# A change to a kernel

A Trainium2 kernel in raw Bass. Each change is traced through the code before it is run; then its result is given, and at the end why.

## The inputs

From the reference program:

~~~python
D_MODEL = 1024
BATCH = 1
SEQ = 256
DEPTH = 2
N_MIXERS = 2
N_LAYERS_A = (DEPTH + 1) // 2
N_LAYERS_B = DEPTH // 2
A_HEADS = 4
A_QK_DIM = D_MODEL // (2 * A_HEADS)
A_V_DIM = D_MODEL // A_HEADS
A_CHUNK = 128
A_HQ = A_HEADS * A_QK_DIM
A_HV = A_HEADS * A_V_DIM
A_IN_COLS = 2 * A_HQ + 2 * A_HV + 2 * A_HEADS
B_HEADS = 8
B_HEAD_DIM = D_MODEL // (2 * B_HEADS)
B_V_DIM = 2 * B_HEAD_DIM
B_ROT_DIM = B_HEAD_DIM // 4
ROPE_THETA = 500000.0
Q_BLOCK = 128
B_IN_COLS = 3 * D_MODEL
N_EXPERTS = 16
N_GROUPS = 4
EXPERTS_PER_GROUP = N_EXPERTS // N_GROUPS
TOP_K = 2
D_EXPERT = 512
MOE_BLOCK = 128
EPS = 1e-6
RW_HEADS = 8
RW_HEAD = 64
RW_DIM = RW_HEADS * RW_HEAD
RW_LORA_W = 64
RW_LORA_A = 64
RW_LORA_G = 128
RW_SPLITS = [RW_DIM, 2 * RW_DIM, 3 * RW_DIM, 3 * RW_DIM + RW_LORA_W,
             3 * RW_DIM + RW_LORA_W + RW_LORA_A]
SG_GROUPS = 4
SG_CHUNK = 128
SG_GROUP_DIM = 128
SG_DIM = SG_GROUPS * SG_GROUP_DIM
AB_IN_DIM = AB_SHIFT_DIM + 2 * SG_DIM
MLA_HEADS = 16
def setup_inputs(seed=0):
    out = dict(first_inputs(seed))
    for name, value in second_inputs(seed + 1).items():
        if name != "x":
            out[name + "_2"] = value
    return out
def setup_inputs(seed=0):
    import zlib
    import numpy as np
    out = dict(_drawn_inputs(seed))
    spreads = {}
    factors = {'a_h_norm': 3.146,
     'b_q_norm': 5.425,
     'b_k_norm': 7.773,
     'b_lam_k1': 2.699,
     'b_lam_k2': 3.351,
     'b_o_norm': 3.678,
     'rw_w2_2': 8.0,
     'rw_a0_2': 2.877,
     'rw_k_k_2': 8.0,
     'rw_k_a_2': 4.887,
     'rw_gn_g_2': 8.0,
     'rw_gn_b_2': 7.707,
     'sg_ln_g_2': 8.0,
     'sg_ln_b_2': 8.0,
     'sg_b_2': 2.749,
     'mla_q_norm_2': 8.0,
     'mla_kv_norm_2': 8.0,
     'moe_b_group_2': 8.0,
     'moe_b_expert_2': 8.0}
    for name, (base, spread) in spreads.items():
        noise = np.random.default_rng([zlib.crc32(name.encode()), seed]).standard_normal(out[name].shape)
        drawn = base * np.exp(spread * noise) if base else spread * noise
        out[name] = jnp.asarray(drawn.astype(out[name].dtype))
    for name, factor in factors.items():
        out[name] = (out[name] * factor).astype(out[name].dtype)
    return out
~~~

## The kernel

This version passes the check below. Parts that the changes do not touch are left out, as marked.

~~~python
from contextlib import ExitStack, contextmanager
import math
import numpy as np
import concourse.bass as bass
from concourse import mybir
F32 = mybir.dt.float32
I32 = mybir.dt.int32
ALU = mybir.AluOpType
ACT = mybir.ActivationFunctionType
AX_X = mybir.AxisListType.X
P = 128
D = 1024
KT = D // P
S = 256
TT = S // P
RING = 6
# ... lines 17 to 28 left out
EPS_COL, LN_EPS_COL, GN_EPS_COL, ONE_COL, WARM_COL = 26, 27, 28, 29, 30
CAP = 64
NARROW = 32
FIXED = 2
# ... lines 33 to 76 left out
    names, at, parts = {}, 0, []
# ... lines 78 to 139 left out
class Chip:
    def __init__(self, nc, t, ctx, cnames):
        self.nc, self.t = nc, t
        def sb(name, shape, dt=F32):
            return ctx.enter_context(nc.sbuf_tensor(name, shape, dt))
        self.ring = sb("ring", [P, RING, SLOT])
        self.X = sb("X", [P, KT, S])
        self.H = sb("H", [P, KT, S])
        self.big = sb("scratch", [P, NBUF * BUF])
        self.B = [self.big[:, i * BUF:(i + 1) * BUF] for i in range(NBUF)]
        self.PS = ctx.enter_context(nc.psum_tensor("PS", [P, 8, BANK], F32))
        self.vec = sb("vec", [P, NVEC])
        self.mod = sb("mod", [P, 96])
        self.small = sb("small", [P, 64])
        self.route = sb("route", [P, 136 + S])
        self.later_in = ctx.enter_context(nc.semaphore("later_in"))
        self.later = 0
        self.left = sb("left", [1, 64], I32)
        self.act_rows = sb("act_rows", [P, 512])
        self.ada_win = sb("ada_windows", [P, KT, 63])
        self.ada_ones = sb("ada_ones", [P, 63])
        self.ident = sb("ident", [P, P])
        self.ones = sb("ones", [P, P])
        self.ones64 = sb("ones64", [P, P])
        self.consts = t["consts"]
        self.cnames = cnames
        self.slot_loaded = [ctx.enter_context(nc.semaphore(f"slot_loaded{i}")) for i in range(RING)]
        self.slot_free = [ctx.enter_context(nc.semaphore(f"slot_free{i}")) for i in range(RING)]
        self.plan = []
        self.used = 0
# ... lines 170 to 175 stand in the diff
        at, _ = VCOL[name]
        return self.vec[:, at + j:at + j + w]
    def const(self, name):
        at, w = self.cnames[name]
        return self.consts[:, at:at + w]
    def row(self, name, j=0, w=None):
        at, ww = RCOL[name]
        w = ww if w is None else w
        return self.t["rows"][0:1, at + j:at + j + w].to_broadcast([P, w])
    def unit(self, u):
        _, a, b = self.plan[u].shape
        return self.ring[:, u % RING, 0:a * b].rearrange("p (a b) -> p a b", b=b)
    def loaded(self, eng, u):
        eng.wait_ge(self.slot_loaded[u % RING], 16 * (u // RING + 1))
    def freed(self, u):
        return self.slot_free[u % RING]
    def load(self, sp, v):
        if v >= len(self.plan) or v in self.dynamic:
            return
        if v >= RING:
            sp.wait_ge(self.slot_free[v % RING], v // RING)
        sp.dma_start(self.unit(v), self.plan[v]).then_inc(self.slot_loaded[v % RING], 16)
    def spare(self, i):
        x, at = self.spare_plan[self.spare_used][i]
# ... lines 200 to 205 left out
    def catch_up(self, sp, most=RING):
        for v in self.pending[:most]:
            self.load(sp, v)
        self.pending = self.pending[most:]
    def refill(self, sp, u0, n):
        for u in range(u0, u0 + n):
            self.load(sp, u + RING)
def w_units(w, widths=None):
    k, n = w.shape
    v = w.rearrange("(k p) n -> p k n", p=P)
    out, at = [], 0
    widths = widths or [min(SLOT // (k // P), n)] * (n // min(SLOT // (k // P), n))
    for b in widths:
        out.append(v[:, :, at:at + b])
        at += b
# ... lines 221 to 227 stand in the diff
    for i, (u, _, _, _) in enumerate(tiles):
        if u is not None:
            last_of[u] = i
    with stage(nc, tag, "chain summed evicted late_evicted aside reply landed") as (
            block, chain, summed, evicted, late_evicted, aside, reply, landed):
        @block.sync
        def _(sp):
# ... lines 235 to 241 stand in the diff
            if i in late:
                eng.wait_ge(late_evicted, sum(j in late for j in range(i + 1)))
            else:
                eng.wait_ge(evicted, sum(j not in late for j in range(i + 1)))
        @block.tensor
        def _(pe):
            seen = -1
            for i, (u, pairs, M, N) in enumerate(tiles):
# ... lines 250 to 264 left out
                last.then_inc(summed, 1)
            if tensor_end:
                tensor_end(pe, aside, reply)
        def evictions(eng):
            link = linker(eng, chain)
            for i, (u, _, M, N) in enumerate(tiles):
# ... lines 271 to 279 left out
                evict(eng, i, C.PS[0:M, i % nb, 0:N]).then_inc(evicted, 1)
# ... lines 281 to 290 left out
        if late or vector:
            @block.vector
            def _(dve):
# ... lines 294 to 296 left out
                for i in sorted(late):
                    dve.wait_ge(summed, i + 1)
                    late_evict(link, i, C.PS[0:tiles[i][2], i % nb, 0:tiles[i][3]]).then_inc(late_evicted, 1)
# ... lines 300 to 302 left out
def cm_tiles(C, u, x, cols=None, m=P, kt=KT, at=0):
    w = C.unit(C.used + u)
    cols = cols or w.shape[2] - at
    return [(u, [(w[:, k, at + j * m:at + (j + 1) * m], x[:, k, :]) for k in range(kt)], m, S)
            for j in range(cols // m)]
def tm_tiles(C, u, x, kt=KT, cols=slice(None)):
    w = C.unit(C.used + u)
# ... lines 310 to 316 stand in the diff
    x = src if center is None else v(center)
    gb = min(2, groups)
    banks = groups // gb
    by_root = floor is not None
    step = 2
    steps = per * gb // step
    with stage(nc, tag, "chain made mean_sum centered squared square_sum logged root scaled landed normed logits") as (
# ... lines 324 to 326 left out
        if loads or ahead or C.pending:
            @block.sync
            def _(sp):
                for dst, s in loads:
                    sp.dma_start(dst, s).then_inc(landed, 16)
# ... lines 332 to 334 left out
                if loads:
                    sp.wait_ge(landed, 16 * len(loads))
        @block.vector
        def _(dve):
            link = linker(dve, chain)
            if before is not None:
                for j in range(groups * per):
                    before(j).then_inc(made, 1)
                dve.wait_ge(made, groups * per)
# ... lines 344 to 369 left out
        def _(act):
            for b in range(banks):
                for i in range(steps):
# ... lines 373 to 375 left out
                    elif before is not None:
                        act.wait_ge(made, j + step)
                    nc.scalar.activation(sq[:, j:j + step, :], x[:, j:j + step, :], ACT.Square).then_inc(squared, 1)
            if by_root:
                warm(C, ACT.Sqrt)
            for b in range(banks):
                o, total = out[:, b * gb:b * gb + gb, :], sums[:, b * gb:b * gb + gb, :]
                act.wait_ge(square_sum, b + 1)
                bias = {} if eps is None else dict(bias=C.small[:, eps:eps + 1])
                nc.scalar.activation(o, total, ACT.Sqrt if by_root else ACT.Ln, scale=1.0 / n, **bias).then_inc(
                    root if by_root else logged, 1)
            if not by_root:
                for b in range(banks):
                    o = out[:, b * gb:b * gb + gb, :]
                    act.wait_ge(logged, b + 1)
                    nc.scalar.activation(o, o, ACT.Exp, scale=-0.5).then_inc(root, 1)
            if affine is not None:
                dst, _, bias = affine
# ... lines 394 to 399 stand in the diff
                act.wait_ge(logits, 1)
                nc.scalar.copy(router.sums(C), C.PS[:, LOGIT_BANK, 0:S])
        @block.tensor
        def _(pe):
            if center is not None:
                for b in range(banks):
                    for g in range(b * gb, b * gb + gb):
                        for j in range(per):
                            if before is not None:
                                pe.wait_ge(made, g * per + j + 1)
# ... lines 410 to 412 left out
            for b in range(banks):
                for g in range(b * gb, b * gb + gb):
                    for j in range(per):
                        tile = g * per + j
                        if tile % step == 0:
                            pe.wait_ge(squared, tile // step + 1)
# ... lines 419 to 424 stand in the diff
                w = P // router.groups
                for k in range(KT):
                    g = k % router.groups
                    pe.wait_ge(normed, k + 1)
                    last = nc.tensor.matmul(C.PS[w * g:w * g + w, LOGIT_BANK, 0:S], router.weights(C, k, w), affine[0][:, k, :],
                                            start=(k == g), stop=(k + router.groups >= KT))
                last.then_inc(logits, 1)
LOGIT_BANK = 6
class Router:
    def __init__(self, outputs, groups, scores=None):
        self.outputs, self.groups, self.scores = outputs, groups, scores
    def weights(self, C, k, w):
        return C.B[8][:, k * self.outputs:k * self.outputs + w]
    def bias(self, C):
# ... lines 439 to 443 left out
def modulated_norm(C, tag, gain, shift, scale, loads=(), before=None, ahead=(), router=None):
# ... lines 445 to 447 left out
    def setup(link):
# ... lines 449 to 452 left out
def layer_norm(C, tag, src, g, b, loads=(), before=None, ahead=(), router=None):
# ... lines 454 to 456 left out
def ada_unit(C, pe, at, u, last_u=23):
# ... lines 458 to 469 left out
        last = C.nc.vector.tensor_scalar(acc, w[:, k, :], c, None, ALU.mult) if k == 0 else \
# ... lines 471 to 476 left out
        last = C.nc.tensor.matmul(C.PS[:, bank, at + j:at + j + 1], fold[:, j * P:(j + 1) * P], C.ones[:, 0:1],
                                  start=True, stop=True)
# ... lines 479 to 483 left out
def begin(C):
    nc, t = C.nc, C.t
    rows = C.B[8][:, 512:1024]
    gain, shift, scale = C.v("norm1", 0, 8), C.mod[:, 0:8], C.mod[:, 8:16]
# ... lines 488 to 568 left out
def add_residual(C, gate):
    def evict(dve, i, ps):
        return C.nc.vector.scalar_tensor_tensor(C.X[:, i, :], ps, gate[:, i:i + 1], C.X[:, i, :], ALU.mult, ALU.add)
    return evict
def add_alpha(C, dst):
    def evict(dve, i, ps):
        return C.nc.vector.scalar_tensor_tensor(dst[:, i, :], C.X[:, i, :], ALPHA, ps, ALU.mult, ALU.add)
    return evict
FILL_BANKS = (6, 7)
class Filler:
    def __init__(self, C, tiles, slots):
        self.C, self.tiles, self.slots = C, tiles, slots
        self.at = self.slot = self.seen = 0
    def place(self, t):
        return self.C.PS[:, FILL_BANKS[t % 2], 0:S]
    def fill(self, pe, made, taken):
        self.slot += 1
        upto = KT * len(self.tiles) * self.slot // self.slots
        while self.at < upto:
            t, k = divmod(self.at, KT)
            u, pairs, _ = self.tiles[t]
            if k == 0:
                if t == 0 or u != self.tiles[t - 1][0]:
                    self.C.loaded(pe, u)
                if t >= 2:
                    pe.wait_ge(taken, t - 1)
            last = self.C.nc.tensor.matmul(self.place(t), *pairs[k], start=(k == 0), stop=(k == KT - 1))
            if k == KT - 1:
                last.then_inc(made, 1)
            self.at += 1
    def made_in(self, slot):
        return len(self.tiles) * slot // self.slots
    def take(self, dve, made, taken, upto):
        while self.seen < upto:
            t = self.seen
            dve.wait_ge(made, t + 1)
            u, _, dst = self.tiles[t]
            if t + 1 == len(self.tiles) or self.tiles[t + 1][0] != u:
                dve.sem_inc(self.C.freed(u), 1)
            self.C.nc.vector.tensor_copy(dst, self.place(t)).then_inc(taken, 1)
            self.seen += 1
def attention(C, tag, items, scale, causal, maps, scores, values, combine, buf, mask, fill=()):
# ... lines 611 to 614 left out
    E = [buf[:, i * W:(i + 1) * W].rearrange("p (m k) -> p m k", m=maps) for i in range(4)]
    at = 4 * W
# ... lines 617 to 622 left out
    ahead = len(first)
    bank = lambda i, w0, w1: C.PS[:, first[i % ahead]:first[i % ahead] + maps, w0:w1]
    filler = Filler(C, fill, 3 * n)
    units = sorted({u for u, _, _ in fill})
    with stage(nc, tag, "chain scored limit expd probs transposed probs_T pv_done out fill_made fill_taken") as (
# ... lines 628 to 711 left out
        def _(act):
            for i in range(n + 4):
# ... lines 714 to 720 left out
                if i >= 4:
# ... lines 722 to 724 left out
                    _, M, _ = values(h, 0)[0]
# ... lines 726 to 728 left out
                if i < n:
                    act.wait_ge(limit, i + 1)
                    if i >= 4:
                        act.wait_ge(transposed, i - 3)
                    for m in range(maps):
                        last = nc.scalar.activation(E[i % 4][:, m, 0:nks[i] * P], C.PS[:, first[i % ahead] + m, 0:nks[i] * P],
                                                    ACT.Exp, bias=mx[i % 4][:, m:m + 1], scale=scale,
# ... lines 736 to 741 stand in the diff
    t, misc = C.t, C.B[4]
    gates = t["a_w_in"].rearrange("(k p) n -> p k n", p=P)[:, :, 3072:3080]
    return [(misc[:, 32 * g:32 * g + 32].rearrange("p (k n) -> p k n", n=4), gates[:, :, 4 * g:4 * g + 4]) for g in range(2)] + [
            (misc[:, 64:64 + 512], C.const("sel")), (misc[:, 576:704], C.const("key_le"))]
# ... lines 746 to 748 left out
def mlstm(C):
    nc = C.nc
    Q, K_ = tiles3(C.B[0], 0, 4), tiles3(C.B[0], 4, 4)
    V = C.B[1].rearrange("p (t v) -> p t v", t=TT)
    O = tiles3(C.B[2])
    NUM = tiles3(C.B[3])
# ... lines 755 to 761 left out
    at = [i for i, x in enumerate(ML_UNITS) if x == "w"]
    tiles = cm_tiles(C, at[0], C.H) + cm_tiles(C, at[1], C.H) + tm_tiles(C, at[2], C.H) + tm_tiles(C, at[3], C.H) \
        + cm_tiles(C, at[4], C.H) + cm_tiles(C, at[5], C.H) \
        + [(None, [(misc[:, 4 * k:4 * k + 36], C.H[:, k, :]) for k in range(KT)], 36, S)]
    def evict(act, i, ps):
# ... lines 767 to 780 left out
        for n, at in enumerate(fold_at):
# ... lines 782 to 848 left out
    with stage(nc, "ml_mix", names) as (block, chain, bcast, scored, lowered, expd, weighted, summed, abs_den, divided, gated,
# ... lines 850 to 881 left out
        def _(act):
# ... lines 883 to 905 left out
            for b in range(2):
                act.wait_ge(square_sum, 2 * b + 2)
                nc.scalar.activation(R4[:, 2 * b:2 * b + 2, :], C.PS[:, 2 * b:2 * b + 2, 0:S], ACT.Ln,
                                     bias=C.small[:, EPS_COL:EPS_COL + 1], scale=1.0 / 256).then_inc(logged, 1)
# ... lines 910 to 947 left out
    tiles = cm_tiles(C, 0, NUM) + cm_tiles(C, 1, NUM)
# ... lines 949 to 953 left out
def diff_attention(C):
    nc = C.nc
    Q, K_ = tiles3(C.B[0]), tiles3(C.B[1])
    V = C.B[2].rearrange("p (t v) -> p t v", t=TT)
    O = tiles3(C.B[3])
# ... lines 959 to 964 left out
    at = [i for i, x in enumerate(DA_UNITS) if x == "w"]
    tiles = sum([cm_tiles(C, u, C.H) for u in at[0:4]], []) + tm_tiles(C, at[4], C.H) + tm_tiles(C, at[5], C.H)
# ... lines 967 to 973 left out
        a, tt = divmod(i - 16, 2)
# ... lines 975 to 1005 left out
    for n, (X, gain) in enumerate(((Q, C.v("b_q_norm")), (K_, C.v("b_k_norm")))):
# ... lines 1007 to 1010 left out
    with ExitStack() as held:
        squared, square_sum, logged, root, normed, scaled, turned, roped, folded, added_up = (
            held.enter_context(nc.semaphore(f"da_{n}")) for n in (
# ... lines 1014 to 1055 left out
        def vector_part(dve, link, evicted, aside, reply, landed):
# ... lines 1057 to 1062 left out
            for cs in (range(4), range(4, 8)):
# ... lines 1064 to 1066 left out
                for c in cs:
                    x, gain, _, r = chunks[c]
# ... lines 1069 to 1084 left out
    def post(link, b):
# ... lines 1086 to 1088 left out
    at = [i for i, x in enumerate(DA_OUT_UNITS) if x == "w"]
# ... lines 1090 to 1105 left out
    project(C, "da_out", cm_tiles(C, at[0], O) + cm_tiles(C, at[1], O), len(DA_OUT_UNITS), add_residual(C, C.mod[:, 64:72]),
            on="dve", loads=moe1_loads(C), vector_at={0: fold_one(0), 1: fold_one(1), 3: fold_one(2), 5: fold_one(3), 8: biased},
# ... lines 1108 to 1112 left out
def mla(C):
# ... lines 1114 to 1116 left out
    V = C.B[4].rearrange("p (t v) -> p t v", t=TT)
    CQ, CKV = tiles3(C.B[5], 0, 2), tiles3(C.B[5], 2, 2)
    kpe = C.B[5][:, 4 * S:5 * S]
    R = tiles3(C.B[5], 5, 2)
    O = tiles3(C.B[6])
# ... lines 1122 to 1124 left out
    WQ = C.big[:, 6 * BUF:8 * BUF].rearrange("p (k h c) -> p k h c", k=2, c=P)
    WK = C.B[8][:, 0:1024].rearrange("p (k c) -> p k c", c=P)
    T = C.B[8][:, 1024:2048].rearrange("p (n h t) -> p n h t", n=2, h=2)
    SQ = C.H[:, :, :].rearrange("p j t -> p (j t)")[:, 0:1024]
    u0 = C.used
    tiles = cm_tiles(C, 0, C.X) + [(None, [(WK[:, k, :], C.X[:, k, :]) for k in range(KT)], P, S)]
# ... lines 1131 to 1145 left out
    def evict(act, i, ps):
# ... lines 1147 to 1150 left out
    def post(link, b):
# ... lines 1152 to 1154 left out
    both = tiles3(C.B[5], 0, 4)
    norm(C, "mla_n", both, 2, 2, C.ones[:, :], 256, EPS_COL, SQ, R, post)
    wkv = C.unit(C.used + 1)
    tiles = [(None, [(WQ[:, k, h, :], CQ[:, k, :]) for k in range(2)], P, S) for h in range(16)]
# ... lines 1159 to 1162 left out
    def evict(act, i, ps):
# ... lines 1164 to 1170 left out
        g, tt = divmod(i - 24, 2)
        return nc.scalar.copy(V[:, tt, g * 512:(g + 1) * 512], ps)
    r, turned = slice(64, 96), slice(96, 128)
    def ropes(dve, link, evicted, aside, reply, landed):
# ... lines 1175 to 1181 left out
        for j in range(8):
            dve.wait_ge(evicted, 2 * j + 2)
# ... lines 1184 to 1186 left out
    XK, XV = tiles3(C.B[8]), C.B[5].rearrange("p (t v) -> p t v", t=TT)
    u0 = C.used
    fill = [(u0 + j // 4, [(C.unit(u0 + j // 4)[:, k, j % 4 * P:(j % 4 + 1) * P], C.H[:, k, :]) for k in range(KT)], XK[:, j, :])
            for j in range(KT)]
    fill += [(u0 + 2, [(C.H[:, k, tt * P:(tt + 1) * P], C.unit(u0 + 2)[:, k, a * S:(a + 1) * S]) for k in range(KT)],
              XV[:, tt, a * S:(a + 1) * S]) for tt in range(TT) for a in range(2)]
    attention(C, "mla_att", [(h, qb) for h in range(16) for qb in range(TT)], 96 ** -0.5, True, 1,
              lambda h, mm, qb, nk: [(QS[h // 8][0:96, h % 8, qb * P:(qb + 1) * P], KS[h // 8][0:96, h % 8, 0:nk * P])],
              lambda h, kb: [(V[:, kb, h * 64:(h + 1) * 64], 64, 0)],
              (lambda h, qb: O[64 * (h % 2):64 * (h % 2) + 64, h // 2:h // 2 + 1, qb * P:(qb + 1) * P], None),
              C.B[7], mask, fill)
# ... lines 1198 to 1223 stand in the diff
        mean_sum, centered, squared, square_sum, logged, root, scaled, normed = (
            held.enter_context(nc.semaphore(f"{tag}_ln_{n}")) for n in (
                "mean_sum", "centered", "squared", "square_sum", "logged", "root", "scaled", "normed"))
        def pe_means(pe, aside, reply):
            for j in range(KT):
                last = nc.tensor.matmul(means, C.ones[:, :], src[:, j, :], start=(j == 0), stop=(j == KT - 1))
            last.then_inc(mean_sum, 1)
        def pe_squares(pe, aside, reply):
            for j in range(KT):
                if j % 2 == 0:
                    pe.wait_ge(squared, j // 2 + 1)
                last = nc.tensor.matmul(squares, C.ones[:, :], sq[:, j, :], start=(j == 0), stop=(j == KT - 1))
            last.then_inc(square_sum, 1)
        def dve_norm(dve, link, evicted, aside, reply, landed):
            dve.wait_ge(mean_sum, 1)
            for j in range(0, KT, 2):
                nc.vector.scalar_tensor_tensor(cen[:, j:j + 2, :], means.unsqueeze(1).to_broadcast([P, 2, S]), -1.0 / D,
                                               src[:, j:j + 2, :], ALU.mult, ALU.add).then_inc(centered, 1)
            dve.wait_ge(centered, KT // 2)
            dve.wait_ge(root, 1)
# ... lines 1244 to 1246 left out
        def act_squares(act, aside, evicted):
            for j in range(0, KT, 2):
                act.wait_ge(centered, j // 2 + 1)
                nc.scalar.activation(sq[:, j:j + 2, :], cen[:, j:j + 2, :], ACT.Square).then_inc(squared, 1)
        def act_root(act, aside, evicted):
            act.wait_ge(square_sum, 1)
            nc.scalar.activation(r, squares, ACT.Ln, bias=C.small[:, LN_EPS_COL:LN_EPS_COL + 1], scale=1.0 / D).then_inc(logged, 1)
            act.wait_ge(logged, 1)
            nc.scalar.activation(r, r, ACT.Exp, scale=-0.5).then_inc(root, 1)
        def act_bias(act, aside, evicted):
            for j in range(KT):
                act.wait_ge(scaled, j + 1)
                nc.scalar.activation(C.X[:, j, :], C.X[:, j, :], ACT.Identity, bias=bias[:, j:j + 1]).then_inc(normed, 1)
        def pe_wait(pe, aside, reply):
            pe.wait_ge(normed, KT)
        if made:
# ... lines 1263 to 1275 stand in the diff
        self.E, self.cap = E, CAP
        self.wide = 4 if E == 16 else 3
        self.first_wide = E == 16
        self.htok = C.B[6].rearrange("p (t d) -> p t d", t=TT)
        self.yacc = tiles3(C.B[7])
        b = C.big[:, 8 * BUF:10 * BUF]
        self.xg = b[:, 0:1024].rearrange("p (k c) -> p k c", k=KT)
        self.yg = b[:, 1024:2048]
        self.gT = b[:, 2048:2048 + S]
        self.gT_next = b[:, 3840:3840 + S]
        self.pick = b[:, 2304:2560].rearrange("p (t c) -> p t c", t=TT)
        self.sil = b[:, 2560:3072]
        self.actT = b[:, 3072:3584].rearrange("p (f c) -> p f c", f=4)
        self.actT_narrow = b[:, 3072:3328].rearrange("p (f c) -> p f c", f=4)
        self.pick_w = b[:, 3584:3840].rearrange("p (t c) -> p t c", t=TT)
        self.act = C.act_rows[:, :]
        w = E + 2
        self.rank = C.route[:, 0:2 * w].rearrange("p (t e) -> p t e", t=TT)
        self.gate = C.route[:, 2 * w:4 * w].rearrange("p (t e) -> p t e", t=TT)
        self.iota = C.route[:, 136:136 + S]
        self.left = C.left[0:1, 0:32]
        self.order = C.left[0:1, 32:32 + E - FIXED]
        self.list_row = C.H[:, :, :].rearrange("p k t -> p (k t)")[0:1, :]
        self.count = self.list_row[:, 544:544 + E]
        self.slots = self.list_row[:, 760:760 + E]
        self.ow_gu = C.big[:, 0:8192]
        self.ow_down = C.big[:, 8192:12288].rearrange("p (k n) -> p k n", k=4)
class Leftover:
    def __init__(self, C, M):
        h = C.H[:, :, :].rearrange("p k t -> p (k t)")
        self.htok = M.htok
        self.pick = h[:, 0:128].rearrange("p (t c) -> p t c", t=TT)
        self.pick_w = h[:, 128:384].rearrange("p (t c) -> p t c", t=TT)
        self.gT_next = h[:, 384:640]
        self.xg = h[:, 640:1152].rearrange("p (k c) -> p k c", k=KT)
# ... lines 1311 to 1331 left out
def route(C, tag, M, X, hier, ahead, sources):
    nc = C.nc
    E, G = M.E, 4
    per = E // G
    router = ROUTER2 if hier else ROUTER1
# ... lines 1337 to 1341 left out
    def take(n, w=None):
        at = o[0]
        o[0] += TT * n
        return b[:, at:at + TT * n].rearrange("p (t n) -> p t n", t=TT)
# ... lines 1346 to 1354 left out
    n, u0 = E - FIXED, C.used
# ... lines 1356 to 1359 left out
    with stage(nc, tag, "chain logits sig chosen ranks ex tokens picked weighed gathered ranked placed ordered") as (
# ... lines 1361 to 1372 left out
        def _(pe):
# ... lines 1374 to 1398 left out
            for k in range(KT):
# ... lines 1400 to 1403 left out
                for tt in range(TT):
                    dst = C.PS[:, k // 4, (k % 4) * P:(k % 4 + 1) * P] if M.first_wide else C.PS[:, 0, 64 * k:64 * k + 64]
# ... lines 1406 to 1530 left out
    live, before, key, one, first = (o1(i) for i in range(5))
# ... lines 1532 to 1553 left out
    for tt in range(TT):
# ... lines 1555 to 1566 left out
def gather(C, M, w, done, rows=None):
# ... lines 1568 to 1570 left out
        for tt in range(TT):
            nc.tensor.matmul(C.PS[:, k // 4, (k % 4) * P:(k % 4) * P + w], M.htok[:, tt, k * P:(k + 1) * P],
                             M.pick[:, tt, 0:w], start=(tt == 0), stop=(tt == 1))
    for tt in range(TT):
        last = nc.tensor.transpose(C.PS[0:rows, 3, tt * P:(tt + 1) * P], M.pick_w[:, tt, 0:rows], C.ident[:, :])
    last.then_inc(done, 1)
def take_gathered(C, M, w, done, rows=None):
# ... lines 1578 to 1582 left out
def row_product(C, x, ws, bank, col=slice(None), ks=None):
# ... lines 1584 to 1594 left out
        for tt in range(TT):
            nc.tensor.matmul(C.PS[:, 0, 64 * k:64 * k + 64], M.htok[:, tt, k * P:(k + 1) * P], M.pick[:, tt, 0:64],
                             start=(tt == 0), stop=(tt == 1))
    for tt in range(TT):
        last = nc.tensor.transpose(C.PS[:, 1, tt * P:(tt + 1) * P], M.pick_w[:, tt, :], C.ident[:, :])
# ... lines 1600 to 1646 left out
        last = nc.tensor.transpose(C.PS[:, bank, f * P:f * P + w], M.act[0:w, f * P:(f + 1) * P], C.ident[0:w, 0:w])
# ... lines 1648 to 1652 left out
        last = nc.tensor.matmul(C.PS[:, bank, j * S:(j + 1) * S], M.yg[0:w, d * P:(d + 1) * P], gT[0:w, :],
                                start=True, stop=True)
# ... lines 1655 to 1661 left out
    E, u0, WIDE = M.E, C.used, M.wide
# ... lines 1663 to 1971 left out
def moe1(C, tag, l):
    t = C.t
    M = Moe(C, 16)
    gu, dn = moe1_rows(t, l)
    src = (lambda e: gu[e, :, 0:4, :], lambda e: gu[e, :, 4:8, :], lambda e: dn[e])
    route(C, tag + "r", M, C.H, False, (2,), src)
    both = M.ow_gu.rearrange("p (k n) -> p k n", k=KT)
# ... lines 1979 to 1981 left out
    def close(k):
# ... lines 1983 to 1985 left out
def moe2(C, tag, l):
    t = C.t
    M = Moe(C, 32)
    g, u, d = moe2_rows(t, l)
    src = (lambda e: g[e], lambda e: u[e], lambda e: d[e])
# ... lines 1991 to 1994 left out
    T = M.yacc
    def close(k):
# ... lines 1997 to 2008 left out
def mixer_ab(C, close):
    nc = C.nc
    B = C.B
# ... lines 2012 to 2015 left out
    MIX = tiles3(B[9])
# ... lines 2017 to 2025 left out
    tiles = cm_tiles(C, 0, C.X) + tm_tiles(C, 1, C.X) + cm_tiles(C, 2, C.X)
# ... lines 2027 to 2032 left out
    def evict(act, i, ps):
# ... lines 2034 to 2062 left out
        both = lambda x: x.unsqueeze(1).to_broadcast([P, TT, 512])
# ... lines 2064 to 2077 left out
        g, tt = divmod(i - first_mix, 2)
# ... lines 2079 to 2081 left out
    def shifts(dve, link, evicted):
        for n in range(3):
            dve.wait_ge(evicted, 12 + 4 * n)
            shift(dve, link, 4 * n, 4, DF[1 + n])
    project(C, "ab_in", tiles, 6, evict, loads=mixer_ab_loads(C), late=late, late_evict=mixed, vector=gate_norm,
            vector_end=shifts, scalar_at={9: gate_root, first_mix + 8: low_rank}, tensor_at={0: whole})
    w2, g2 = B[9][:, 0:512], B[9][:, 512:1024]
    r, k, v = PR[:, 0:4, :], PR[:, 4:8, :], PR[:, 8:12, :]
    A, G = half(B[3], 0), half(B[3], 1)
    LW, CS = half(B[4], 0), half(B[4], 1)
    KK, BV = half(B[5], 0), half(B[5], 1)
    K2, E = half(B[6], 0), half(B[6], 1)
    At, Bt, Kt, Rt = half(B[7], 0), half(B[7], 1), half(B[8], 0), half(B[8], 1)
    RN = half(B[8], 1)
# ... lines 2096 to 2098 left out
    Bs, Ks = BV, K2
    by_chunk = lambda x: x.rearrange("p j (c u) -> p j c u", u=RC)
    to_end = PC.unsqueeze(3).to_broadcast([P, 4, S // RC, RC])
    Btok, Ktok = (B[4][:, i * 1024:(i + 1) * 1024].rearrange("p (t c) -> p t c", t=TT) for i in range(2))
    Htok, Vtok = (B[2][:, i * 1024:(i + 1) * 1024].rearrange("p (t c) -> p t c", t=TT) for i in range(2))
# ... lines 2104 to 2120 stand in the diff
                        last = nc.tensor.transpose(C.PS[:, turned_at[n] + tt, j * P:(j + 1) * P],
                                                   src[:, j, tt * P:(tt + 1) * P], C.ident[:, :])
                last.then_inc(turned, 1)
            low_rank(0, w2[0:64, :], PR[0:64, 12, :])
            for j in range(4):
                if j % 2 == 0:
                    pe.wait_ge(squared, j // 2 + 1)
                last = nc.tensor.matmul(bank_sums[:, j, :], C.ones64[:, :], SQ[:, j, :], start=True, stop=True)
# ... lines 2129 to 2143 stand in the diff
                act.wait_ge(scaled_k, 2 * i + 2)
                nc.scalar.activation(SQ[:, 2 * i:2 * i + 2, :], KK[:, 2 * i:2 * i + 2, :], ACT.Square).then_inc(squared, 1)
# ... lines 2146 to 2152 stand in the diff
            act.wait_ge(logged, 1)
            nc.scalar.activation(RN, RN, ACT.Exp, scale=-0.5).then_inc(root, 1)
# ... lines 2155 to 2168 stand in the diff
            for j in range(4):
                nc.vector.tensor_scalar(KK[:, j, :], k[:, j, :], C.v("rw_k_k_2", j), None, ALU.mult).then_inc(scaled_k, 1)
            link(nc.vector.memset(E, 1.0))
            link(nc.vector.memset(flat(E).rearrange("p (n c) -> p n c", c=RC)[:, :, 0:1], 0.0))
            dve.wait_ge(evicted, 4)
            link(nc.vector.tensor_scalar(LW, LW, -math.exp(-0.5), None, ALU.mult))
            link(nc.vector.tensor_tensor_scan(flat(CS), flat(E), flat(LW), 0.0, ALU.mult, ALU.add))
            dve.wait_ge(square_sum, 1)
            nc.vector.tensor_scalar(RN, bank_sums, 1e-24, None, ALU.max).then_inc(floored, 1)
            link(nc.vector.tensor_tensor(LW, CS, LW, ALU.subtract))
            dve.wait_ge(evicted, 8)
# ... lines 2180 to 2185 left out
            last.then_inc(bonus_in, 1)
            dve.wait_ge(root, 1)
            link(nc.vector.tensor_tensor(KK, KK, RN, ALU.mult))
            dve.sem_inc(unit_k, 1)
            link(nc.vector.tensor_tensor(BV, KK, A, ALU.mult))
            dve.wait_ge(expd, 1)
            link(nc.vector.tensor_tensor(Kt, K2, Bt, ALU.mult))
            link(nc.vector.tensor_tensor(Bt, BV, Bt, ALU.mult))
            dve.wait_ge(expd, 2)
            link(nc.vector.tensor_copy(PC, by_chunk(Rt)[:, :, :, RC - 1]))
            nc.vector.tensor_tensor(by_chunk(Bs), by_chunk(Bt), to_end, ALU.mult).then_inc(made, 1)
            nc.vector.tensor_tensor(by_chunk(Ks), by_chunk(Kt), to_end, ALU.mult).then_inc(made, 1)
# ... lines 2198 to 2222 left out
    with stage(nc, "rw_tri", names) as (block, chain, product, ut, um, ot, w_begun, nt, mb, mk, squared, taken, applied, grown,
# ... lines 2224 to 2307 left out
        def _(dve):
            mark, need = marker(dve, chain)
            for tb in range(TT):
# ... lines 2311 to 2335 left out
                for g in range(2):
# ... lines 2337 to 2339 left out
                    ys, ps = Y[:, hs[g], :], bank(bk(tb, 4) + g)
# ... lines 2341 to 2373 left out
    unit = Hf[:, 0:64]
    YT, YI = half(B[8], 0), half(B[1], 1)
# ... lines 2376 to 2482 left out
    def setup(link):
# ... lines 2484 to 2486 left out
    def post(link, b):
        w = slice(2 * b, 2 * b + 2)
        for j in range(2 * b, 2 * b + 2):
            last = nc.vector.scalar_tensor_tensor(YI[:, j, :], YI[:, j, :], C.v("rw_gn_g_2", j), RN[:, j, :], ALU.mult, ALU.mult)
# ... lines 2491 to 2501 stand in the diff
        units = [w for e in range(0, n, 2) for x in parts for w in (x[e], x[e + 1])]
        spare.append(list(zip(units[3:6], buffers)))
        dynamic.update(range(len(plan) + 3, len(plan) + len(units) - 3))
        return units[0:3] + units[6:]
# ... lines 2506 to 2509 left out
    for l in range(2):
        if l == 0:
            plan += mixed(ML_UNITS, iter(w_units(t["a_w_in"][:, 0:3072]))) + w_units(t["a_w_out"])
        else:
            plan += mixed(DA_UNITS, iter(w_units(t["b_w_in"]))) + mixed(DA_OUT_UNITS, iter(w_units(t["b_w_out"])))
        gu, dn = moe1_rows(t, l)
        plan += experts_of((gu[:, :, 0:4, :], gu[:, :, 4:8, :], dn), 16, (1, 2, 0))
# ... lines 2517 to 2529 stand in the diff
    with ExitStack() as ctx:
        C = Chip(nc, t, ctx, cnames)
        C.plan, C.spare_plan, C.dynamic = weight_plan(t)
        begin(C)
        close = None
        for l in range(2):
            mod = C.mod[:, 48 * l:48 * l + 48]
            if l:
                modulated_norm(C, f"n1_{l}", C.v("norm1", 8 * l, 8), mod[:, 0:8], mod[:, 8:16], (), close)
            (mlstm, diff_attention)[l](C)
            modulated_norm(C, f"n2_{l}", C.v("norm2", 8 * l, 8), mod[:, 24:32], mod[:, 32:40], ahead=(0, 1), router=ROUTER1)
# ... lines 2541 to 2548 stand in the diff
        assert C.used == len(C.plan)
        with stage(nc, "end", "stored") as (block, stored):
            @block.sync
# ... lines 2552 to 2606 left out
~~~

## The check

Each version is built for the chip and then run in the instruction-level simulator with its race detector on. The run must end, and the outputs must be finite and agree with the reference within bounds. A version can fail by a data race, a semaphore race, a deadlock, NaN or inf, wrong values, a read of memory that it has not written, or a refusal by the build. The simulator fills memory that was never written with NaN and refuses most reads of bytes that still belong to an earlier tile. The race detector takes semaphore waits and drains, with what follows from them, as order. Queue order serves between TensorE's matmuls and transposes, except in the row-tile case below; on another engine it does not order a compute instruction's write after an earlier compute instruction's read, whatever the distance. It also counts as data races, when nothing orders them, two engines on one PSUM bank and 32-partition quadrant, reads included; two matmuls from different row tiles of one tiling mode into one bank and quadrant; and two Pool instructions in which different Q7 cores both read or both write the same 16 partitions, the cores being counted from each operand's start partition. A wait on an engine's compute instruction covers its earlier compute instructions. Most reads of SBUF or PSUM bytes last written under another tensor's name are refused, padding included.

## Change 1, to the kernel above

~~~diff
--- before.py
+++ after.py
@@ -170,6 +170,7 @@
         self.spare_loaded = [ctx.enter_context(nc.semaphore(f"spare_loaded{i}")) for i in range(3)]
         self.spare_plan = []
         self.dynamic = set()
+        self.values_made = ctx.enter_context(nc.semaphore("values_made"))
         self.pending = []
         self.spare_used = 0
     def v(self, name, j=0, w=1):
@@ -221,7 +222,7 @@
     assert at == n
     return out
 def project(C, tag, tiles, units, evict, on="act", nb=4, loads=(), late={}, late_evict=None,
-            vector=None, vector_end=None, scalar_at={}, tensor_at={}, tensor_end=None, vector_at={}):
+            vector=None, vector_end=None, scalar_at={}, tensor_at={}, tensor_end=None, vector_at={}, refills=None):
     nc = C.nc
     u0 = C.used
     last_of = {}
@@ -235,7 +236,11 @@
             for dst, src in loads:
                 sp.dma_start(dst, src).then_inc(landed, 16)
             C.catch_up(sp)
-            C.refill(sp, u0, units)
+            if refills is None:
+                C.refill(sp, u0, units)
+            else:
+                for v in range(u0 + RING, u0 + RING + refills):
+                    C.load(sp, v)
             if loads:
                 sp.wait_ge(landed, 16 * len(loads))
         def gone(eng, i):
@@ -310,7 +315,7 @@
     return [(u, [(x[:, k, tt * P:(tt + 1) * P], w[:, k, cols]) for k in range(kt)], P, w[:, 0, cols].free_size())
             for tt in range(TT)]
 def norm(C, tag, src, groups, per, mat, n, eps, sq, out, post=None, affine=None, center=None, floor=None,
-         setup=None, loads=(), before=None, ahead=(), router=None):
+         setup=None, loads=(), before=None, ahead=(), router=None, fill=None):
     nc = C.nc
     v = lambda x: x if len(x.shape) == 3 else x.rearrange("p (j t) -> p j t", t=S)
     src, sq = v(src), v(sq)
@@ -394,6 +399,8 @@
                 for k in range(per):
                     act.wait_ge(scaled, k + 1)
                     nc.scalar.activation(dst[:, k, :], dst[:, k, :], ACT.Identity, bias=bias[:, k:k + 1]).then_inc(normed, 1)
+            if fill is not None:
+                fill[1](act)
             if router is not None:
                 if router.scores:
                     table(C, router.scores)
@@ -419,6 +426,8 @@
                         last = nc.tensor.matmul(sums[:, g, :], mat, sq[:, tile, :],
                                                 start=(j == 0), stop=(j == per - 1))
                 last.then_inc(square_sum, 1)
+            if fill is not None:
+                fill[0](pe)
             if router is not None:
                 if loads:
                     pe.wait_ge(landed, 16 * len(loads))
@@ -736,6 +745,34 @@
                                                     accum_out=sm[i % 4][:, m:m + 1])
                     last.then_inc(expd, 1)
     C.used += len(units)
+class MemoryValues:
+    BANKS = (2, 3)
+    def __init__(self, C, units, mem):
+        self.C, self.units, self.mem = C, units, mem
+        self.at = 0
+    def keep(self):
+        return self.C.ring[:, self.mem % RING, KT * S:].rearrange("p (t v) -> p t v", t=TT)
+    def fill(self, pe, n):
+        C, M = self.C, self.C.unit(self.mem)
+        for self.at in range(self.at, self.at + n):
+            t, k = divmod(self.at, KT)
+            a, tt = divmod(t, TT)
+            if self.at == 0:
+                C.loaded(pe, self.mem)
+            if k == 0 and tt == 0:
+                C.loaded(pe, self.units[a])
+            last = C.nc.tensor.matmul(C.PS[:, self.BANKS[tt], :], M[:, k, tt * P:(tt + 1) * P], C.unit(self.units[a])[:, k, :],
+                                      start=(k == 0), stop=(k == KT - 1))
+            if k == KT - 1:
+                last.then_inc(C.values_made, 1)
+        self.at += 1
+    def take(self, act, t):
+        C = self.C
+        a, tt = divmod(t, TT)
+        act.wait_ge(C.values_made, t + 1)
+        C.nc.scalar.copy(self.keep()[:, tt, a * 512:(a + 1) * 512], C.PS[:, self.BANKS[tt], :])
+        if tt == TT - 1:
+            act.sem_inc(C.freed(self.units[a]), 1)
 def tiles3(x, j0=0, n=KT):
     return x[:, j0 * S:(j0 + n) * S].rearrange("p (j t) -> p j t", t=S)
 def mlstm_loads(C):
@@ -1198,26 +1235,26 @@
     T = tiles3(C.B[0])
     project(C, "mla_out", cm_tiles(C, 0, O) + cm_tiles(C, 1, O), 2, add_alpha(C, T), on="dve")
     return T
-def cross_attention_loads(C):
-    return [(tiles3(C.B[5]), C.t["mem_T"])]
-def cross_attention(C, tag, src, gain, bias, made=False):
+def cross_attention(C, tag, src, gain, bias, begun=None):
     nc = C.nc
     Q, O = tiles3(C.B[1]), tiles3(C.B[4])
-    M, K_, V = (C.H[:, :, :], tiles3(C.B[8]), C.B[5]) if made else (tiles3(C.B[5]), tiles3(C.B[2]), C.B[3])
-    V = V.rearrange("p (t v) -> p t v", t=TT)
-    units = 3 if made else 6
-    tiles = [] if made else cm_tiles(C, 0, M) + cm_tiles(C, 1, M) + tm_tiles(C, 2, M)
-    keys = 0 if made else 8
-    tiles += tm_tiles(C, units - 3, M)
+    made = begun is None
+    if made:
+        M, K_, V = C.H[:, :, :], tiles3(C.B[8]), C.B[5].rearrange("p (t v) -> p t v", t=TT)
+        units, n_values = 3, 2
+        tiles = tm_tiles(C, 0, M)
+    else:
+        M, K_, V = C.unit(begun.mem), tiles3(C.B[2]), begun.keep()
+        units, n_values = 7, 1
+        tiles = tm_tiles(C, 1, M)[1:] + cm_tiles(C, 2, M) + cm_tiles(C, 4, M)
     first_q = len(tiles)
     tiles += cm_tiles(C, units - 2, C.X) + cm_tiles(C, units - 1, C.X)
     def evict(act, i, ps):
-        if i < keys:
-            return nc.scalar.copy(K_[:, i, :], ps)
+        if i < n_values:
+            return nc.scalar.copy(V[:, TT - n_values + i, 512:1024], ps)
         if i >= first_q:
             return nc.scalar.copy(Q[:, i - first_q, :], ps)
-        a, tt = divmod(i - first_q + 4, 2)
-        return nc.scalar.copy(V[:, tt, a * 512:(a + 1) * 512], ps)
+        return nc.scalar.copy(K_[:, i - n_values, :], ps)
     cen, sq, r = tiles3(C.B[6]), tiles3(C.B[7]), C.B[9][:, 0:S]
     means, squares = C.PS[:, 4, 0:S], C.PS[:, 5, 0:S]
     with ExitStack() as held:
@@ -1263,13 +1300,17 @@
             at = dict(tensor_at={0: pe_means, 1: pe_squares, first_q: pe_wait}, scalar_at={0: act_squares, 1: act_root, 2: act_bias})
         else:
             at = dict(tensor_at={1: pe_means, 3: pe_squares, first_q: pe_wait}, scalar_at={1: act_squares, 3: act_root, 5: act_bias})
-        project(C, tag + "in", tiles, units, evict, vector=dve_norm, **at)
+        project(C, tag + "in", tiles, units, evict, vector=dve_norm, refills=None if made else 3, **at)
     attention(C, tag + "att", [(h, qb) for h in range(4) for qb in range(TT)], 256 ** -0.5, False, 1,
               lambda h, mm, qb, nk: [(Q[:, 2 * h + k, qb * P:(qb + 1) * P], K_[:, 2 * h + k, :]) for k in range(2)],
               lambda h, kb: [(V[:, kb, h * 256 + x * P:h * 256 + (x + 1) * P], P, x) for x in range(2)],
               (lambda h, qb: O[:, 2 * h:2 * h + 2, qb * P:(qb + 1) * P], None), C.B[6], None)
     T = tiles3(C.B[0])
-    project(C, tag + "out", cm_tiles(C, 0, O) + cm_tiles(C, 1, O), 2, add_alpha(C, T), on="dve")
+    at = {}
+    if not made:
+        C.pending = list(range(begun.mem + RING, C.used + RING))
+        at = dict(vector_at={0: lambda dve, link, aside, reply: dve.sem_inc(C.freed(begun.mem), 1)})
+    project(C, tag + "out", cm_tiles(C, 0, O) + cm_tiles(C, 1, O), 2, add_alpha(C, T), on="dve", **at)
     return T
 class Moe:
     def __init__(self, C, E):
@@ -2104,17 +2145,19 @@
     SQ = At
     banks = lambda at: C.PS[:, at:at + 2, :].rearrange("p b (h t) -> p (b h) t", t=S)
     bank_sums, bank_bonus = banks(4), banks(0)
-    turned_at = (6, 2, 4)
-    names = "chain scaled_k squared square_sum floored logged root unit_k summed evicted bonus_in bonus expd made turned"
+    bank_rank = lambda j: C.PS[:, (0, 1, 6, 7)[j], 0:S]
+    turned_at = (6, 6, 4)
+    values = MemoryValues(C, (C.used + 2, C.used + 3), C.used + 5)
+    names = "chain scaled_k squared square_sum floored logged root unit_k summed evicted bonus_in bonus expd made turned v_taken"
     with stage(nc, "rw_prep", names) as (block, chain, scaled_k, squared, square_sum, floored, logged, root, unit_k, summed, evicted,
-                                         bonus_in, bonus, expd, made, turned):
+                                         bonus_in, bonus, expd, made, turned, v_taken):
         @block.tensor
         def _(pe):
             def low_rank(j0, lhsT, rhs):
                 for j in range(4):
                     if j0 + j >= 4:
                         pe.wait_ge(evicted, j0 + j - 3)
-                    nc.tensor.matmul(C.PS[:, j, 0:S], lhsT[:, j * P:(j + 1) * P], rhs, start=True, stop=True).then_inc(summed, 1)
+                    nc.tensor.matmul(bank_rank(j), lhsT[:, j * P:(j + 1) * P], rhs, start=True, stop=True).then_inc(summed, 1)
             def turn(n, src):
                 for tt in range(TT):
                     for j in range(4):
@@ -2129,15 +2172,22 @@
             last.then_inc(square_sum, 1)
             low_rank(4, w2[64:128, :], PR[64:128, 12, :])
             low_rank(8, g2, PR[:, 13, :])
+            values.fill(pe, 7)
+            pe.wait_ge(evicted, 12)
             turn(0, v)
-            pe.wait_ge(evicted, 12)
             pe.wait_ge(bonus_in, 1)
             for j in range(4):
                 last = nc.tensor.matmul(bank_bonus[:, j, :], C.ones64[:, :], E[:, j, :], start=True, stop=True)
             last.then_inc(bonus, 1)
-            for n, src in ((1, Bs), (2, Ks)):
-                pe.wait_ge(made, n)
-                turn(n, src)
+            values.fill(pe, 5)
+            pe.wait_ge(v_taken, 1)
+            pe.wait_ge(made, 1)
+            turn(1, Bs)
+            values.fill(pe, 1)
+            pe.wait_ge(floored, 1)
+            pe.wait_ge(made, 2)
+            turn(2, Ks)
+            values.fill(pe, 3)
         @block.scalar
         def _(act):
             for i in range(2):
@@ -2146,7 +2196,7 @@
             for n, (dst, bias) in enumerate(((LW, "rw_w0_2"), (A, "rw_a0_2"))):
                 for j in range(4):
                     act.wait_ge(summed, 4 * n + j + 1)
-                    nc.scalar.activation(dst[:, j, :], C.PS[:, j, 0:S], ACT.Sigmoid, bias=C.v(bias, j)).then_inc(evicted, 1)
+                    nc.scalar.activation(dst[:, j, :], bank_rank(j), ACT.Sigmoid, bias=C.v(bias, j)).then_inc(evicted, 1)
             table(C, LOG_EXP)
             act.wait_ge(floored, 1)
             nc.scalar.activation(RN, RN, ACT.Ln).then_inc(logged, 1)
@@ -2155,14 +2205,18 @@
             nc.scalar.activation(Bt, CS, ACT.Exp, scale=-1.0).then_inc(expd, 1)
             for j in range(4):
                 act.wait_ge(summed, 8 + j + 1)
-                nc.scalar.copy(G[:, j, :], C.PS[:, j, 0:S]).then_inc(evicted, 1)
+                nc.scalar.copy(G[:, j, :], bank_rank(j)).then_inc(evicted, 1)
             act.wait_ge(unit_k, 1)
             nc.scalar.activation(Rt, CS, ACT.Exp).then_inc(expd, 1)
             nc.scalar.activation(At, LW, ACT.Exp).then_inc(expd, 1)
             act.wait_ge(expd, 3)
             for n, dst in enumerate((Vtok, Btok, Ktok)):
                 act.wait_ge(turned, n + 1)
-                nc.scalar.copy(dst, C.PS[:, turned_at[n]:turned_at[n] + 2, :])
+                last = nc.scalar.copy(dst, C.PS[:, turned_at[n]:turned_at[n] + 2, :])
+                if n == 0:
+                    last.then_inc(v_taken, 1)
+                    values.take(act, 0)
+            values.take(act, 1)
         @block.vector
         def _(dve):
             link = linker(dve, chain)
@@ -2491,11 +2545,11 @@
         link(last)
         link(nc.vector.tensor_tensor(YI[:, w, :], YI[:, w, :], BON[:, w, :], ALU.add))
         nc.vector.tensor_tensor(MIX[:, w, :], YI[:, w, :], G[:, w, :], ALU.mult)
-    norm(C, "rw_gn", YT, 4, 1, C.ones64[:, :], 64, GN_EPS_COL, B[7][:, 0:1024], RN, post, center=YI, setup=setup)
+    norm(C, "rw_gn", YT, 4, 1, C.ones64[:, :], 64, GN_EPS_COL, B[7][:, 0:1024], RN, post, center=YI, setup=setup,
+         fill=(lambda pe: values.fill(pe, 8), lambda act: values.take(act, 2)))
     T = tiles3(B[0])
-    project(C, "ab_out", cm_tiles(C, 0, MIX) + cm_tiles(C, 1, MIX), 2, add_alpha(C, T), on="dve",
-            loads=cross_attention_loads(C))
-    return T
+    project(C, "ab_out", cm_tiles(C, 0, MIX) + cm_tiles(C, 1, MIX), 2, add_alpha(C, T), on="dve")
+    return T, values
 def weight_plan(t):
     plan, spare, dynamic = [], [], set()
     def experts_of(parts, n, buffers):
@@ -2517,13 +2571,17 @@
     for l in range(2):
         if l == 0:
             w = w_units(t["ab_w_in_2"], [512, 512, 512, 256, 512, 512])
+            xa = w_units(t["xa_wkv_2"][0])
             plan += w[4:6] + w[3:4] + w[0:3] + w_units(t["ab_w_out_2"])
+            plan += xa[2:4] + xa[0:1] + [t["mem_T"]] + xa[1:2]
         else:
             w = t["mla_w_in_2"]
             plan += w_units(w[:, 0:512]) + [w.rearrange("(k p) n -> p k n", p=P)[:, :, 448:544]]
             plan += w_units(t["mla_wq_b_2"]) + w_units(t["mla_wkv_b_2"])
             plan += w_units(t["xa_wkv_2"][l])[0:3] + w_units(t["mla_w_out_2"])
-        plan += w_units(t["xa_wkv_2"][l])[3 * l:] + w_units(t["xa_wq_2"][l]) + w_units(t["xa_wo_2"][l])
+        if l:
+            plan += w_units(t["xa_wkv_2"][l])[3:]
+        plan += w_units(t["xa_wq_2"][l]) + w_units(t["xa_wo_2"][l])
         plan += experts_of(moe2_rows(t, l), 32, (2, 0, 1))
     return plan, spare, dynamic
 def two_blocks(nc, t, cnames, out):
@@ -2541,8 +2599,8 @@
             close = moe1(C, f"moe1_{l}", l)
         for l in range(2):
             gb = lambda n: (C.v(f"ln{n}_g_2", 8 * l, 8), C.v(f"ln{n}_b_2", 8 * l, 8))
-            T = mla(C) if l else mixer_ab(C, close)
-            T = cross_attention(C, f"xa{l}", T, *gb(1), l > 0)
+            T, begun = (mla(C), None) if l else mixer_ab(C, close)
+            T = cross_attention(C, f"xa{l}", T, *gb(1), begun)
             layer_norm(C, f"ln2_{l}", T, *gb(2), moe2_loads(C, l), ahead=(0,), router=ROUTER2)
             T, last = moe2(C, f"moe2_{l}", l)
             layer_norm(C, f"ln3_{l}", T, *gb(3), (), last)
~~~

### Trace

1. Hunks in order.
 - Chip gains semaphore `values_made`.
 - `project` gains `refills`.
 - `norm` gains `fill`: `fill[0](pe)` after the square sums, `fill[1](act)` after the affine part.
 - `MemoryValues`: PSUM banks 2 and 3, output in the upper part of ring slot `mem % RING`.
 - `cross_attention`: new tile list, `refills=3`, V in the ring, `pending` plus a DVE `sem_inc` in the out projection.
 - `rw_prep`: low-rank banks become 0, 1, 6, 7; `turned_at` becomes (6, 6, 4); semaphore `v_taken`; fills of 7, 5, 1, 3; takes 0 and 1.
 - `rw_gn`: fill 8, take 2. `ab_out` loses its loads.
 - `weight_plan`: new order for l=0, with `mem_T` as a unit.
 - `two_blocks` passes `begun`.

2. Unit numbers. Let U be `C.used` after `ab_in` (6 units). Plan: U, U+1 are `ab_w_out`; U+2, U+3 are xa[2], xa[3]; U+4 is xa[0]; U+5 is `mem_T`; U+6 is xa[1]; U+7, U+8 are wq; U+9, U+10 are wo. `MemoryValues(C, (C.used + 2, C.used + 3), C.used + 5)` names exactly the value columns and the memory. In cross attention `C.used` is U+2: relative 1 is U+3, 2 is U+4, 4 is U+6, and `units - 2`, `units - 1` are 5 and 6, so U+7 and U+8. All agree.

3. Fill counter. `for self.at in range(self.at, self.at + n)` evaluates its range once. fill(7) covers 0..6 and leaves 7; fill(5) covers 7..11; fill(1) covers 12; fill(3) covers 13..15; fill(8) covers 16..23. Tile 0 ends at 7 (bank 2), tile 1 at 15 (bank 3), tile 2 at 23 (bank 2). Increments occur at 7, 15 and 23, so `values_made` reaches 3. Tile 3 is left, which `tm_tiles(C, 1, M)[1:]` computes and `V[:, TT - 1 + 0, 512:1024]` receives. Every quarter of V is written once.

4. Does the kept half fit? A 512-wide unit takes 8*512 = 4096 floats; `mem_T` takes 8*256 = 2048, and `keep()` needs 2*1024 = 2048 after it. The DMA of `mem_T` writes only `0:a*b`, so it never touches the upper half. The slot's prior owner U-1 is freed before the DMA, the PE waits on `loaded(mem)`, and ACT waits on `values_made`. The bytes are under the name `ring` throughout. The write is ordered.

5. Are the units in the ring in time? `ab_in` refills U..U+5, so both value units and the memory are requested before `rw_prep`. `ab_out` refills U+6, U+7. Cross-in loads `range(U+8, U+11)`: U+8 needs U+2 free, U+9 needs U+3, U+10 needs U+4. U+2 is freed by `act.sem_inc` in take(1), after `values_made` 2, by which time both tiles reading it are done. U+3 is last used by tile 0 and U+4 by tiles 1..4, ahead of the q tiles. No loop.

6. Refill after that. `C.used` is U+9, so `pending` is U+11..U+14, needing U+5, U+6, U+7, U+8. The last three are released in cross-in. U+5 is released by the DVE `sem_inc` at tile 0 of the out projection, after the attention stage that reads V. U+9 and U+10 were requested earlier, so the out tiles do not depend on SP passing that wait. Then refill calls `load` for U+15, U+16; like U+14 they are in `dynamic`, so `load` returns at once. No number is left out or doubled, and each unit has one release. The `vector_at` calling code is left out; `da_out` passes a `vector_at` on the same engine.

7. Low-rank banks in `rw_prep`. `low_rank(0)` writes 0, 1, 6, 7; `low_rank(4)` waits evicted 1..4 and `low_rank(8)` waits 5..8, each matching the read of its own bank by `bank_rank(j)`. Squares sit in 4, 5. `turn(0, v)` targets 6, 7, which the G copies now read; is that guarded? `pe.wait_ge(evicted, 12)` moved in front of it. It closes, and also covers the bonus in banks 0, 1.

8. Second turn. `turn(1, Bs)` reuses 6, 7, read by the Vtok copy. `pe.wait_ge(v_taken, 1)` stands before it, and the increment is attached to that copy. `turn(2, Ks)` uses 4, 5, read by the DVE `tensor_scalar` that increments `floored`; the PE waits on it. Bank 2 is read in take(0) while the PE may be in bank 3, 6 or 7. Bank 2 is next written in `rw_gn`, a later stage.

9. Could the new waits deadlock? The PE waits evicted 12; ACT reaches it through floored (DVE after `square_sum`, already issued) and summed 12 (already issued). `bonus_in` needs evicted 8. ACT waits `unit_k` after root, then expd 3, then turned 1, given after evicted 12. It raises `v_taken` before take(0), so the PE, having issued fill(5), is released in any case. take(0) needs `values_made` 1 from fill(5), which stands behind only `bonus_in`. made 1 needs expd 2, issued before the turned waits. take(1) needs fill(3), behind made 2 and floored. The graph has no cycle.

10. `rw_gn`. The fill follows the square-sum matmuls, with `U+3` loaded. The definitions of `sums` and the means lie in lines left out. For groups=4, `banks` is 2. If means occupied bank 2, the `squared` waits follow `centered` and so the DVE mean reads; only sums in bank 2 would conflict, which no printed line shows. ACT take(2) waits only on the PE, and the PE waits for nothing from it.

11. Cross-in schedule: 17 tiles, `first_q` 9. Project banks are 0..3, means 4, squares 5. means at 1, squares at 3, bias at scalar 5, `pe_wait` at 9: ACT at 5 stands behind evictions 0..4, whose tiles precede 9. Keys at i=1..8 write `K_` 0..7, and Q starts at i=9. For the second block `tm_tiles(C, 0, M)` has two tiles writing V rows 0, 1 at 512:1024, the same places as `divmod(i + 2, 2)` before.

12. Other effects. The l=0 plan grows by one unit, shifting slots modulo 6 for later stages; the printed accesses use `u % RING`, and the MoE body is left out. `mem_T` is no longer put in B[5]; block 0 reads it from the ring, and block 1 reads H as before. Operands are legal: matmul to 512 fp32 columns is one bank, and ACT reads PSUM and writes SBUF.

13. Forecast: no fault follows from printed lines. The riskiest new access is the reuse of banks 6 and 7 by `turn(1, Bs)`, closed by `pe.wait_ge(v_taken, 1)`; next is V in the ring slot, held until the DVE increment after attention. Remaining doubt lies in the bank map of `norm` and the MoE slot arithmetic.

Verdict before the run: it passes the check (chance of passing: 82 in 100).

### Result

The version passed the check. It also gave the right result on a Trainium2 chip.

## Why change 1 passed

A near version failed with a data race:

~~~text
PsumBankConflict: PSUM bank conflict (core 0): Activation READ(PS) and the earlier PE WRITE(PS) both use PSUM bank 0, partitions 0-31, and nothing orders them: the earlier instruction is PE instruction #2539 and engine Activation is only synchronized with PE instructions through #2538.
Prior Instruction I-7986 :  PE Matmult out=[dt.float32@PS_set+256:[[4096, 128], [1, 256]]] in=[dt.float32@scratch_set+3072:[[20480, 64], [1, 256]], dt.float32@scratch_set+18560:[[20480, 64], [1, 128]]] start_tensor_calc=True stop_tensor_calc=True tile_size=(64, 128) tile_position=(0, 0)  update:S[rw_prep_summed]++1
[cut]
~~~

From that version to this one:

~~~diff
--- before.py
+++ after.py
@@ -2145,5 +2145,6 @@
     SQ = At
     banks = lambda at: C.PS[:, at:at + 2, :].rearrange("p b (h t) -> p (b h) t", t=S)
-    bank_sums, bank_bonus, bank_rank = banks(4), banks(0), banks(0)
+    bank_sums, bank_bonus = banks(4), banks(0)
+    bank_rank = lambda j: C.PS[:, (0, 1, 6, 7)[j], 0:S]
     turned_at = (6, 6, 4)
     values = MemoryValues(C, (C.used + 2, C.used + 3), C.used + 5)
@@ -2157,5 +2158,5 @@
                     if j0 + j >= 4:
                         pe.wait_ge(evicted, j0 + j - 3)
-                    nc.tensor.matmul(bank_rank[:, j, :], lhsT[:, j * P:(j + 1) * P], rhs, start=True, stop=True).then_inc(summed, 1)
+                    nc.tensor.matmul(bank_rank(j), lhsT[:, j * P:(j + 1) * P], rhs, start=True, stop=True).then_inc(summed, 1)
             def turn(n, src):
                 for tt in range(TT):
@@ -2172,7 +2173,7 @@
             low_rank(4, w2[64:128, :], PR[64:128, 12, :])
             low_rank(8, g2, PR[:, 13, :])
-            turn(0, v)
             values.fill(pe, 7)
             pe.wait_ge(evicted, 12)
+            turn(0, v)
             pe.wait_ge(bonus_in, 1)
             for j in range(4):
@@ -2196,5 +2197,5 @@
                 for j in range(4):
                     act.wait_ge(summed, 4 * n + j + 1)
-                    nc.scalar.activation(dst[:, j, :], bank_rank[:, j, :], ACT.Sigmoid, bias=C.v(bias, j)).then_inc(evicted, 1)
+                    nc.scalar.activation(dst[:, j, :], bank_rank(j), ACT.Sigmoid, bias=C.v(bias, j)).then_inc(evicted, 1)
             table(C, LOG_EXP)
             act.wait_ge(floored, 1)
@@ -2205,5 +2206,5 @@
             for j in range(4):
                 act.wait_ge(summed, 8 + j + 1)
-                nc.scalar.copy(G[:, j, :], bank_rank[:, j, :]).then_inc(evicted, 1)
+                nc.scalar.copy(G[:, j, :], bank_rank(j)).then_inc(evicted, 1)
             act.wait_ge(unit_k, 1)
             nc.scalar.activation(Rt, CS, ACT.Exp).then_inc(expd, 1)
~~~

In `rw_prep`, ScalarE reads each low-rank product once `act.wait_ge(summed, 4 * n + j + 1)` is met, while TensorE may already be writing the next one. Nothing orders that read against matmul j+1, so the two must lie in different banks. `bank_rank = lambda j: C.PS[:, (0, 1, 6, 7)[j], 0:S]` provides that. Reuse of one bank is ordered by `pe.wait_ge(evicted, j0 + j - 3)`.

The near version had `bank_rank` equal to `banks(0)`, which puts j=0 and j=1 in bank 0 and j=2 and j=3 in bank 1. Its message shows a matmul that writes `PS_set+256`, the second half of bank 0, with Activation synchronized only through #2538, one instruction before #2539. The K of 64, `rw_prep_summed` and `tile_position=(0, 0)` name `low_rank(0)`, since the operands of `low_rank(4)` start at partition 64; the write at +256 is its j=1. The message does not print the read, but synchronization through #2538, the j=0 matmul, makes it the read of j=0.

The rule is in the message and in the Trainium skill's PSUM page: two engines on one bank and quadrant conflict when nothing orders them; by the page disjoint columns are included, and the chip raises an error when the two accesses happen at once. The near version on a chip: not run.

Since the new map takes banks 6 and 7, `turn(0, v)` had to move behind `pe.wait_ge(evicted, 12)`, which waits for the last `G` copies.

The trace in hindsight. The forecast was right. Step 7 comes closest: it gives each rank product its own bank and closes `turn(0, v)`, but never asks about the unordered read of j beside the write of j+1.

Step 8, "while the PE may be in bank 3, 6 or 7": false; `take(0)` does not hold back `turn(2, Ks)`, so 4 and 5 are possible too. Bank 2 stays clear. That bank 2 is next written in `rw_gn` is unsupported: `rw_tri` stands between the two stages, and its bank map is left out.

Step 9, "which stands behind only `bonus_in`": false; `values.fill(pe, 5)` also stands behind `evicted` 12. There is still no cycle.

Step 4 takes a slot of 4096 floats although `SLOT` is not printed. Steps 6, 10 and 12 lean on left-out lines. The pass settles the `norm` bank map and the MoE slot doubt for this run.

To carry over. When PSUM tiles are repacked while one engine evicts tile j as another writes later tiles, check that every tile whose write nothing orders after the read of tile j lies in a different bank or quadrant from it, and that every new user of the chosen banks waits for their last reader.
